# A change to a kernel

A Trainium2 kernel in Tile. Each change is traced through the code before it is run; then its result is given, and at the end why.

## The inputs

From the reference program:

~~~python
D_MODEL = 2048
BATCH = 1
SEQ = 256
DEPTH = 1
HEAD_DIM = 128
N_HEADS_A = 8
N_HEADS_B = 8
D_A = N_HEADS_A * HEAD_DIM
D_B = N_HEADS_B * HEAD_DIM
D_MIX = D_A + D_B
IDX_HEADS = 16
IDX_DIM = 64
DSA_TOPK_MAX = 256
MOBA_BLOCK = 256
MOBA_TOPK_MAX = 3
DSA_Q_CHUNK = 64
MOBA_Q_CHUNK = 16
RMS_EPS = 1e-6
NEG_INF = -1e30
COL_WIDTHS = [D_A, D_A, D_A, D_A,
              IDX_HEADS * IDX_DIM, IDX_DIM, IDX_HEADS,
              D_B, D_B, D_B, D_B]
D_IN = sum(COL_WIDTHS)
COL_SPLITS = [int(s) for s in np.cumsum(COL_WIDTHS)[:-1]]
CHUNK = 64
N_META = 16
D_ATTN = D_MODEL // 2
ATTN_HEADS = D_ATTN // HEAD_DIM
POOL_WINDOWS = (2, 4, 8, 16)
N_POOL_GROUPS = len(POOL_WINDOWS)
D_POOL = D_MODEL // 2
POOL_GROUP_DIM = D_POOL // N_POOL_GROUPS
D_FF = 11 * D_MODEL // 4
CONV_WIDTH = 3
Q_BLOCK = 128
EPS = 1e-6
SPLIT_SIZES = (D_ATTN, D_ATTN, D_ATTN, ATTN_HEADS, D_POOL, D_MODEL, D_MODEL)
SPLIT_IDX = tuple(int(i) for i in np.cumsum(SPLIT_SIZES)[:-1])
def setup_inputs(seed=0):
    out = dict(first_inputs(seed))
    for name, value in second_inputs(seed + 1).items():
        if name != "x":
            out[name + "_2"] = value
    return out
def setup_inputs(seed=0):
    import zlib
    import numpy as np
    out = dict(_drawn_inputs(seed))
    spreads = {}
    factors = {'b_ada': 5.698,
     'g_norm': 4.213,
     'q_norm_a': 8.0,
     'k_norm_a': 8.0,
     'k_norm_idx': 5.832,
     'q_norm_b': 8.0,
     'k_norm_b': 8.0,
     'mix_pre_g_2': 3.045,
     'mix_post_g_2': 13.31,
     'ffn_pre_g_2': 9.49,
     'ffn_conv_b_2': 10.053,
     'ffn_post_g_2': 20.787}
    for name, (base, spread) in spreads.items():
        noise = np.random.default_rng([zlib.crc32(name.encode()), seed]).standard_normal(out[name].shape)
        drawn = base * np.exp(spread * noise) if base else spread * noise
        out[name] = __import__('jax').numpy.asarray(drawn.astype(out[name].dtype))
    for name, factor in factors.items():
        out[name] = (out[name] * factor).astype(out[name].dtype)
    return out
~~~

## The kernel

This version passes the check below. Parts that the changes do not touch are left out, as marked.

~~~python
from contextlib import ExitStack
import numpy as np
import concourse.bass as bass
import concourse.bacc as bacc
import concourse.tile as tile
from concourse import mybir
from concourse._compat import with_exitstack
from concourse.bass_utils import run_bass_kernel_spmd
F32 = mybir.dt.float32
F32R = mybir.dt.float32r
BF16 = mybir.dt.bfloat16
AF = mybir.ActivationFunctionType
ALU = mybir.AluOpType
AX = mybir.AxisListType
PSUM = bass.MemoryType.PSUM
RAW, HI, LO, PAIRS = 8, 4, 4, 44
P = 128
D = 2048
KC = D // P
T = 256
NM = 16
TM = T + NM
Q0 = NM - 2
TQ = TM - Q0
H = 8
IH, ID = 16, 64
TOPK = 64
EPS = 1e-6
FF = 11 * D // 4
NFF = FF // P
NHALF = 2
FH = NFF // NHALF
KS = (3, 4, 4, 5)
KGROUPS = tuple((sum(KS[:j]), n) for j, n in enumerate(KS))
BIG = 1e33
NEG = -1e30
GONE = -3e38
SLOPES = [2.0 ** -(i + 1) for i in range(H)]
WINDOWS = (2, 4, 8, 16)
TMB = [("ka", 1024), ("qa", 0), ("va", 2048), ("kb", 6224), ("qb", 5200)]
C_ZA, C_QI, C_KI, C_VB, C_ZB = 3072, 4096, 5120, 7248, 8272
VEC = {}
def _vec_layout():
    at = 0
    for name, n in (("bada", 48), ("gnorm", 16), ("qna", 1), ("kna", 1), ("kni", 1), ("qnb", 1), ("knb", 1),
                    ("pre", 16), ("bq", 8), ("bk", 8), ("bv", 8), ("bf", 1), ("bu", 8), ("bga", 16), ("bgp", 16),
                    ("psc", 8), ("post", 16), ("fpre", 16), ("cw", 3 * 88), ("cb", 88)):
        VEC[name] = (at, n)
        at += n
    return at
NVEC = _vec_layout()
def pack(inp):
# ... lines 53 to 55 left out
    out["xT"] = a["x"][0].T.reshape(KC, P, T).transpose(1, 0, 2)
    out["metaT"] = a["meta_tokens_2"].T.reshape(KC, P, NM).transpose(1, 0, 2)
    wa = a["w_ada"][0].T.reshape(48, P, 2, 1024)
    out["wada"] = wa.transpose(0, 2, 1, 3)
    def fm(w):
        k, n = w.shape
        t = w.reshape(k // 1024, 8, P, n // P, P)
        return t.transpose(3, 0, 2, 1, 4).reshape(n // P, k // 1024, P, 1024)
    def tk(w):
        k, n = w.shape
        return w.reshape(k // P, P, n // 512, 512).transpose(2, 0, 1, 3)
    w = a["w_in"][0]
    out["w1t"] = np.concatenate([tk(w[:, c:c + 1024]) for _, c in TMB])
    out["w1q"] = tk(w[:, C_QI:C_QI + 1024])
    out["w1i"] = w[:, C_KI:C_KI + 80].reshape(2, 8, P, 80).transpose(0, 2, 1, 3).reshape(2, P, 640)
# ... lines 71 to 87 left out
    out["fpost"] = np.broadcast_to(a["ffn_post_g_2"][0].reshape(4, 1, 512), (4, P, 512))
    vec = np.zeros((P, NVEC), f)
    def put(name, v):
        at, n = VEC[name]
        v = np.asarray(v)
        if v.shape[0] % P == 0:
            vec[:, at:at + n] = v.reshape(n, P).T
        else:
            vec[:v.shape[0], at] = v
    put("bada", a["b_ada"][0])
    put("gnorm", a["g_norm"][0])
    put("qna", a["q_norm_a"][0])
    put("kna", a["k_norm_a"][0])
    put("kni", np.concatenate([a["k_norm_idx"][0]] * 2))
    put("qnb", a["q_norm_b"][0])
    put("knb", a["k_norm_b"][0])
    put("pre", a["mix_pre_g_2"][0])
    put("bq", b[:1024])
    put("bk", b[1024:2048])
    put("bv", b[2048:3072])
    put("bf", b[3072:3080])
    put("bu", b[3080:4104])
    put("bga", b[4104:6152])
    put("bgp", b[6152:])
    put("psc", a["pool_scale_2"][0])
    put("post", a["mix_post_g_2"][0])
    put("fpre", a["ffn_pre_g_2"][0])
    put("cw", a["ffn_conv_w_2"][0].reshape(-1))
    put("cb", a["ffn_conv_b_2"][0])
    out["cT"] = a["c"][0].reshape(KC, P).T
    out["vec"] = vec
    return {k: np.ascontiguousarray(v) for k, v in out.items()}
@with_exitstack
def tile_hybrid_layers(ctx: ExitStack, tc: tile.TileContext, i: dict, out: bass.AP, dbg=None):
    nc = tc.nc
    dbg = dbg or (lambda *a: None)
    cp = ctx.enter_context(tc.tile_pool(name="const", bufs=1))
    wp = ctx.enter_context(tc.tile_pool(name="weights", bufs=1))
    up = ctx.enter_context(tc.tile_pool(name="pairs", bufs=PAIRS))
    sp = ctx.enter_context(tc.tile_pool(name="small", bufs=2))
    pm = ctx.enter_context(tc.tile_pool(name="pm", bufs=4, space=PSUM))
    pS = ctx.enter_context(tc.tile_pool(name="ps", bufs=2, space=PSUM))
    pT = ctx.enter_context(tc.tile_pool(name="pt", bufs=2, space=PSUM))
    keep = tc.keep_in_program_order
    def pair(name, shape=(P, 2, TM), dt=F32):
        return up.tile(list(shape), dt, name=name, tag="pair")
    def bank(name, f=2):
        return pair(name, (P, f, 512 // f))
    def tmp(name):
        return sp.tile([P, TM], F32, name=name, tag="tmp", bufs=4)
    def big(name):
        return sp.tile([P, 432], F32, name=name, tag="big", bufs=4)
    def ps_mm():
        return pm.tile([P, 512], F32, name="mm", tag="mm")
    def ps_s():
        return pS.tile([P, 512], F32, name="sc", tag="s")
    def ps_t():
        return pT.tile([P, 512], F32, name="tp", tag="t")
    def wraw(src, n=1024):
        r_ = wp.tile([P, 1024], F32, name="wr", tag="wr", bufs=RAW)
        d = r_[:, :n]
        if len(src.shape) == 3:
            d = d.rearrange("p (a b) -> p a b", a=src.shape[1])
        nc.sync.dma_start(d, src)
        return r_
    def wload(src, n=1024):
        r_ = wraw(src, n)
        h = wp.tile([P, 1024], F32R, name="wh", tag="wh", bufs=HI)
        lo = wp.tile([P, 1024], F32R, name="wl", tag="wl", bufs=LO)
        nc.scalar.copy(h[:, :n], r_[:, :n])
        nc.vector.tensor_tensor(lo[:, :n], r_[:, :n], h[:, :n].bitcast(F32), op=ALU.subtract)
        return h, lo
    def act_pair():
        t = pair("ap", dt=F32R)
        return t[:, 0, :], t[:, 1, :]
    def split(src, n):
        h, lo = act_pair()
        nc.scalar.copy(h[:, :n], src)
        nc.vector.tensor_tensor(lo[:, :n], src, h[:, :n].bitcast(F32), op=ALU.subtract)
        return h, lo
    def split_scaled(src, col, n):
        h, lo = act_pair()
        nc.scalar.activation(h[:, :n], src, AF.Copy, scale=col)
        nc.vector.scalar_tensor_tensor(lo[:, :n], src, col, h[:, :n].bitcast(F32), op0=ALU.mult, op1=ALU.subtract)
        return h, lo
    def mm3(ps, l, r_, start, stop):
        if len(l) == 1 or len(r_) == 1:
            nc.tensor.matmul(ps, l[-1], r_[-1], start=start, stop=stop)
            return
        nc.tensor.matmul(ps, l[0], r_[0], start=start, stop=False)
        nc.tensor.matmul(ps, l[0], r_[1], start=False, stop=False)
        nc.tensor.matmul(ps, l[1], r_[0], start=False, stop=stop)
    def cut(t, s):
        return tuple(x[:, s] for x in t)
    def fm_chunk(tiles, acts, n, first=0, m=P, off=0):
        ps = ps_mm()
        total = sum(t[1] for t in tiles)
        at = 0
        for src, nk in tiles:
            w = wload(src, nk * m)
            for j in range(nk):
                mm3(ps[:m, :n], cut(w, slice(j * m, (j + 1) * m)), cut(acts[first + at], slice(off, off + n)),
                    at == 0, at == total - 1)
                at += 1
        return ps
    def square(src, n):
        q = tmp("sq")[:, :n]
        nc.scalar.activation(q, src, AF.Square)
        return q
    def sumsq_add(ssum, src, n, first):
        if first:
            nc.scalar.activation(ssum[:, :n], src, AF.Square)
        else:
            nc.vector.tensor_tensor(ssum[:, :n], ssum[:, :n], square(src, n), op=ALU.add)
    def hold_clock(src, n):
        ps = ps_mm()
        for _ in range(n):
            nc.tensor.matmul(ps[:, :src.shape[-1]], ones, src, start=True, stop=True)
    def rsqrt_of(parts, count, n, ps=None, warm=0):
        ps = (ps_t() if ps is None else ps)[:, :n]
        for j, q in enumerate(parts):
            nc.tensor.matmul(ps, ones, q[:, :n], start=j == 0, stop=j == count - 1)
        y = sp.tile([P, TM], F32, name="rinv", tag="rinv", bufs=2)[:, :n]
        v_ = tmp("rv")[:, :n]
        t = tmp("rt")[:, :n]
        nc.scalar.activation(t, ps, AF.Ln, bias=eps, scale=1.0 / D)
        nc.scalar.activation(y, t, AF.Exp, scale=-0.5)
        nc.vector.tensor_scalar(v_, ps, 1.0 / D, EPS, op0=ALU.mult, op1=ALU.add)
        if warm:
            hold_clock(v_, warm)
        nc.vector.tensor_tensor(t, y, y, op=ALU.mult)
        nc.vector.scalar_tensor_tensor(t, t, -0.5, v_, op0=ALU.mult, op1=ALU.mult)
        nc.vector.scalar_tensor_tensor(y, t, 1.5, y, op0=ALU.add, op1=ALU.mult)
        return y
    def warm_ln():
        tc.keep_in_program_order(nc.scalar.preload_act_table_set("natural_log_exp_and_others"))
    def ssum_tile():
        return sp.tile([P, TM], F32, name="ss", tag="ss", bufs=2)
    r = cp.tile([P, KC, TM], F32, name="r")
    vec = cp.tile([P, NVEC], F32, name="vec")
    sc = cp.tile([P, 2, KC], F32, name="sc")
    nc.scalar.dma_start(sc[:, 0, :], i["cT"])
    nc.scalar.preload_act_table_set("exp_and_others")
    for j in range(4):
        nc.sync.dma_start(r[:, 4 * j:4 * j + 4, NM:], i["xT"][:, 4 * j:4 * j + 4, :])
    w00 = []
    for c in (0, 16):
        w00 += [wraw(i["wada"][c, hf]) for hf in range(2)]
        if c == 0:
            nc.sync.dma_start(vec, i["vec"])
    def v(name, j=0, n=1):
        at = VEC[name][0] + j
        return vec[:, at:at + n]
    ones = cp.tile([P, P], F32, name="ones")
    nc.vector.memset(ones, 1.0)
    eps = cp.tile([P, 1], F32, name="eps")
    nc.vector.memset(eps, EPS)
    ident = cp.tile([P, P], F32, name="ident")
    nc.gpsimd.memset(ident, 1.0)
    nc.gpsimd.affine_select(ident, ident, pattern=[[-1, P]], compare_op=ALU.is_equal, fill=0.0, base=0, channel_multiplier=1)
    ps = ps_t()
    for _ in range(5):
        nc.tensor.matmul(ps[:, :P], ones, ones, start=True, stop=True)
    nc.scalar.activation(sc[:, 1, :], sc[:, 0, :], AF.Tanh, scale=0.5)
    nc.vector.scalar_tensor_tensor(sc[:, 1, :], sc[:, 1, :], 1.0, sc[:, 0, :], op0=ALU.add, op1=ALU.mult)
    cB = cp.tile([P, 2, 1024], F32, name="cB")
    for j in range(4):
        ps = ps_mm()
        for q in range(4):
            k = 4 * j + q
            nc.tensor.matmul(ps[:, q * P:q * P + P], sc[:, 1, k:k + 1].to_broadcast([P, P]), ident, start=True, stop=True)
        nc.vector.tensor_scalar(cB[:, j // 2, (j % 2) * 512:(j % 2) * 512 + 512], ps, 0.5, None, op0=ALU.mult)
    neghalf = cp.tile([P, 16], F32, name="neghalf")
    nc.gpsimd.memset(neghalf, -0.5)
    HALF = (slice(0, 128), slice(128, 384))
    dist = pair("dist", (P, 384))
    for b, s in enumerate(HALF):
        n = s.stop - s.start
        nc.gpsimd.iota(dist[:, s], pattern=[[-1, n]], base=128 * b, channel_multiplier=1, allow_small_or_imprecise_dtypes=True)
        nc.gpsimd.affine_select(dist[:, s], dist[:, s], pattern=[[-1, n]], compare_op=ALU.is_ge, fill=BIG, base=128 * b, channel_multiplier=1)
    mod = cp.tile([P, 48], F32, name="mod")
    mpart = cp.tile([P, 48, 3], F32, name="mpart")
    qg = cp.tile([P, 2], F32, name="qg")
    nc.gpsimd.tensor_scalar(mpart[:, :, 2], v("bada", 0, 48), 0.0, None, op0=ALU.add)
    nc.gpsimd.tensor_scalar(mpart[:, 16:32, 2], mpart[:, 16:32, 2], 1.0, None, op0=ALU.add)
    nc.vector.tensor_scalar(qg[:, 0:1], v("qna"), P ** -0.5, None, op0=ALU.mult)
    nc.vector.tensor_scalar(qg[:, 1:2], v("qnb"), P ** -0.5, None, op0=ALU.mult)
    junk = [pair("junk", (P, 1024), BF16) for _ in range(2)]
    def ada(col, ws=None):
        for hf in range(2):
            w = ws.pop(0) if ws else wraw(i["wada"][col, hf])
            nc.vector.tensor_tensor_reduce(junk[hf], w, cB[:, hf, :], 1.0, 0.0, op0=ALU.mult, op1=ALU.add,
                                           accum_out=mpart[:, col, hf:hf + 1])
    def mod_sum(c0, n):
        nc.vector.tensor_reduce(mod[:, c0:c0 + n], mpart[:, c0:c0 + n, :], axis=AX.X, op=ALU.add)
    hA = {}
    RINV = [None]
    def make_h(k):
        x = tmp("xh")[:, :T]
        nc.vector.scalar_tensor_tensor(x, r[:, k, NM:], v("gnorm", k), RINV[0], op0=ALU.mult, op1=ALU.mult)
        nc.vector.tensor_reduce(mod[:, k:k + 17:16], mpart[:, k:k + 17:16, :], axis=AX.X, op=ALU.add)
        h, lo = act_pair()
        nc.scalar.activation(h[:, :T], x, AF.Identity, scale=mod[:, 16 + k:17 + k], bias=mod[:, k:k + 1])
        nc.scalar.activation(x, x, AF.Identity, scale=mod[:, 16 + k:17 + k], bias=mod[:, k:k + 1])
        nc.vector.tensor_tensor(lo[:, :T], x, h[:, :T].bitcast(F32), op=ALU.subtract)
        hA[k] = (h, lo)
    NG = len(KGROUPS)
    acc = {}
    def acc_add(key, ps, g):
        if g == 0 or key in resident:
            acc[key] = bank("acc")
            nc.scalar.copy(acc[key].rearrange("p a b -> p (a b)"), ps)
        else:
            d = acc[key].rearrange("p a b -> p (a b)")
            nc.vector.tensor_tensor(d, ps, d, op=ALU.add)
    def k_tiles(src, k0, n):
        k = k0
        while k < k0 + n:
            m = min(2, k0 + n - k)
            yield [(k + j, j * 512) for j in range(m)], w_at(src, k, m)
            k += m
    def w_at(src, k, m):
        return wload(src[k:k + m].rearrange("a p f -> p a f"), m * 512)
    resident = {("ka", b, hf): None for b in range(2) for hf in range(2)}
    def tm_block(g, nm, b, src, k0, n):
        keys = [(nm, b, hf) for hf in range(2)]
        pss = []
        for hf, key in enumerate(keys):
            if key in resident:
                if g == 0:
                    resident[key] = ps_s() if hf == 0 else ps_t()
                pss.append(resident[key])
            else:
                pss.append(ps_mm())
        for ks, w in k_tiles(src, k0, n):
            for k, o in ks:
                for hf in range(2):
                    first = k == (0 if keys[hf] in resident else k0)
                    last = k == (KC if keys[hf] in resident else k0 + n) - 1
                    mm3(pss[hf], cut(hA[k], slice(hf * 128, hf * 128 + 128)), cut(w, slice(o, o + 512)), first, last)
        for hf, key in enumerate(keys):
            if key not in resident or g == NG - 1:
                acc_add(key, pss[hf], g)
    def quad(g, k0, n):
        pss = {}
        tiles = {}
        out = []
        def begin():
            for b in range(4):
                for hf in range(2):
                    key = (TMB[b // 2][0], b % 2, hf)
                    if key in resident:
                        if g == 0:
                            resident[key] = ps_s() if hf == 0 else ps_t()
                        pss[key] = resident[key]
                    else:
                        pss[key] = ps_mm()
        def load(k):
            m = min(2, k0 + n - k)
            for b in range(4):
                w = w_at(i["w1t"][b], k, m)
                for j in range(m):
                    tiles[b, k + j] = w, j * 512
        def step(k):
            if k == k0:
                begin()
            if (k - k0) % 2 == 0 and (0, k) not in tiles:
                load(k)
            for b in range(4):
                w, o = tiles.pop((b, k))
                for hf in range(2):
                    key = (TMB[b // 2][0], b % 2, hf)
                    mm3(pss[key], cut(hA[k], slice(hf * 128, hf * 128 + 128)), cut(w, slice(o, o + 512)),
                        k == (0 if key in resident else k0), k == (KC if key in resident else k0 + n) - 1)
            if k == k0 + n - 1:
                for key, ps in pss.items():
                    if key not in resident or g == NG - 1:
                        acc_add(key, ps, g)
        return [(1.38 * 4, k, lambda k=k: step(k)) for k in range(k0, k0 + n)], load
    def fq_block(g, b, src, k0, n):
        ws = list(k_tiles(src, k0, n))
        for j in range(2):
            ps = ps_mm()
            for f in (2 * j, 2 * j + 1):
                for ks, w in ws:
                    for k, o in ks:
                        mm3(ps[:, (f % 2) * T:(f % 2) * T + T], cut(w, slice(o + f * P, o + f * P + P)), cut(hA[k], slice(0, T)),
                            k == k0, k == k0 + n - 1)
            acc_add(("qi", 2 * b + j), ps, g)
    def ki_block():
        ps = fm_chunk([(i["w1i"][0], 8), (i["w1i"][1], 8)], hA, T, m=ID + IH)
        t = tmp("ki")
        nc.scalar.copy(t[:ID + IH, :T], ps[:ID + IH, :T])
        tp = ps_mm()
        for hf in range(2):
            nc.tensor.transpose(tp[:, hf * 128:hf * 128 + ID + IH], t[:ID + IH, hf * 128:hf * 128 + 128], ident[:ID + IH, :ID + IH])
        return [tp[:, hf * 128:hf * 128 + ID + IH] for hf in range(2)]
    def group_steps(g):
        k0, n = KGROUPS[g]
        st, load = quad(g, k0, n)
        st += [(1.38 * n, k0 + n - 1, lambda b=b: fq_block(g, b, w1q[b], k0, n)) for b in range(2)]
        st += [(1.38 * n, k0 + n - 1, lambda b=b: tm_block(g, TMB[b // 2][0], b % 2, i["w1t"][b], k0, n)) for b in range(4, 10)]
        return st, load
    def ada_steps(k):
        def last():
            ada(16 + k)
            make_h(k)
        return [lambda: ada(k), last]
    def run(steps, ahead, at):
        for cost, k, f in steps:
            while ahead and (ahead[0][0] < at + cost or ahead[0][1] <= k):
                ahead.pop(0)[2]()
            f()
            at += cost
        return at
    w1q = [i["w1q"][b] for b in range(2)]
    warm_ln()
    sqs = []
    for j in range(8):
        q = bank("sq")
        nc.scalar.activation(q, r[:, 2 * j:2 * j + 2, NM:], AF.Square)
        if j >= 4 and j % 2 == 1:
            nc.vector.tensor_tensor(sqs[-1], sqs[-1], q, op=ALU.add)
        else:
            sqs.append(q)
    nsum = [q[:, j, :] for q in sqs for j in range(2)]
    RINV[0] = rsqrt_of(nsum, len(nsum), T)
    for c in (0, 16):
        ada(c, w00)
    make_h(0)
    groups = [group_steps(g) for g in range(NG)]
    groups[0][1](0)
    ahead = []
    t = 0
    for g in range(NG - 1):
        k0, n = KGROUPS[g + 1]
        length = 16.6 * KGROUPS[g][1]
        a = (5.5 * KGROUPS[g][1] if g == 0 else 5.5 * (KGROUPS[g][1] - 1))
        z = length + 5.5 * (n - 1) - 9
        ahead += [(t + a + (z - a) * (j + e / 2) / (n - 0.5), k0 + j, f) for j in range(n) for e, f in enumerate(ada_steps(k0 + j))]
        t += length
    ahead = [(0, k, f) for k in range(1, KS[0]) for f in ada_steps(k)] + ahead
    at = 0
    for g in range(NG - 1):
        at = run(groups[g][0], ahead, at)
        if g == 0:
            keep(nc.sync.dma_start(r[:, :, :NM], i["metaT"]))
    heads = {}
    def head_norm(key, gain):
        nss = sp.tile([P, 16], F32, name="nss", bufs=2)
        nrs = sp.tile([P, 16], F32, name="nrs", bufs=2)
        for blk in range(2):
            for f in range(2):
                a = acc[key, blk, f].rearrange("p a b -> p (a b)")
                for h in range(4):
                    sqt = tmp("sq")
                    at = blk * 8 + f * 4 + h
                    nc.scalar.activation(sqt[:, :P], a[:, h * P:h * P + P], AF.Square, accum_out=nss[:, at:at + 1])
        nc.vector.tensor_scalar(nss, nss, 1.0 / P, EPS, op0=ALU.mult, op1=ALU.add)
        nc.gpsimd.tensor_tensor(nrs, nss, neghalf, op=ALU.pow)
        for blk in range(2):
            av = [acc[key, blk, f].rearrange("p a b -> p (a b)").rearrange("p (h d) -> p h d", h=4) for f in range(2)]
            for f in range(2):
                at = blk * 8 + f * 4
                nc.vector.tensor_tensor(av[f], av[f], nrs[:, at:at + 4, None].to_broadcast([P, 4, P]), op=ALU.mult)
            for pr in range(2):
                t = ps_t()
                for h in range(2):
                    for f in range(2):
                        nc.tensor.transpose(t[:, h * T + f * 128:h * T + f * 128 + 128], av[f][:, 2 * pr + h, :], ident)
                d = bank("hT")
                nc.scalar.activation(d.rearrange("p a b -> p (a b)"), t, AF.Copy, scale=gain)
                heads[key, 4 * blk + 2 * pr] = d[:, 0, :]
                heads[key, 4 * blk + 2 * pr + 1] = d[:, 1, :]
    at = run(groups[NG - 1][0][:KS[-1]], ahead, at)
    steps = [f for _, _, f in groups[NG - 1][0][KS[-1]:]]
    head_norm("ka", v("kna"))
    kiw = ki_block()
    kq = pair("kq", (P, 2, 2, ID))
    wix = sp.tile([P, 2, IH], F32, name="wix", bufs=1)
    kss = sp.tile([P, 2], F32, name="kss", bufs=1)
    krs = sp.tile([P, 2], F32, name="krs", bufs=1)
    for hf in range(2):
        sqt = tmp("sq")
        nc.scalar.activation(sqt[:, :ID], kiw[hf][:, :ID], AF.Square, accum_out=kss[:, hf:hf + 1])
        nc.scalar.activation(wix[:, hf, :], kiw[hf][:, ID:ID + IH], AF.Copy, scale=IH ** -0.5)
    nc.vector.tensor_scalar(kss, kss, 1.0 / ID, EPS, op0=ALU.mult, op1=ALU.add)
    nc.gpsimd.tensor_tensor(krs, kss, neghalf[:, :2], op=ALU.pow)
    for hf in range(2):
        for j in range(2):
            nc.vector.tensor_scalar(kq[:, hf, j, :], kiw[hf][:, :ID], krs[:, hf:hf + 1], None, op0=ALU.mult)
    kiT = pair("kiT", (P, T))
    def ki_transpose():
        tp = ps_t()
        for hf in range(2):
            nc.tensor.transpose(tp[:, hf * 128:hf * 128 + 128], kq[:, hf].rearrange("p a b -> p (a b)"), ident)
        nc.scalar.activation(kiT, tp[:, :T], AF.Copy, scale=v("kni"))
    score = pair("score", (P, 384))
    def index_head(hh):
        b = ID * (hh % 2)
        ch = hh // 2
        qt = acc["qi", ch // 2][b:b + ID, ch % 2, :]
        L = ps_s()
        nc.tensor.matmul(L[:, 0:128], qt[:, 0:128], kiT[b:b + ID, 0:128], start=True, stop=True)
        nc.tensor.matmul(L[:, 128:384], qt[:, 128:256], kiT[b:b + ID, :], start=True, stop=True)
        rl = big("rl")
        nc.scalar.activation(rl[:, :384], L[:, :384], AF.Relu, scale=ID ** -0.5)
        for hf, s in enumerate(HALF):
            w = wix[:, hf, hh:hh + 1]
            if hh == 0:
                nc.vector.tensor_scalar(score[:, s], rl[:, s], w, None, op0=ALU.mult)
            else:
                nc.vector.scalar_tensor_tensor(score[:, s], rl[:, s], w, score[:, s], op0=ALU.mult, op1=ALU.add)
    distm = pair("distm", (P, 384))
    m8 = sp.tile([P, 2, 8], F32, name="m8", bufs=1)
    def topk_start():
        for b, s in enumerate(HALF):
            nc.gpsimd.affine_select(score[:, s], score[:, s], pattern=[[-1, s.stop - s.start]], compare_op=ALU.is_ge, fill=NEG,
                                    base=128 * b, channel_multiplier=1)
    def topk_round():
        for hf, s in enumerate(HALF):
            nc.vector.max(m8[:, hf, :], score[:, s])
            nc.vector.match_replace(score[:, s], m8[:, hf, :], score[:, s], GONE)
    def topk_end():
        nc.vector.tensor_scalar(distm, score, -2e38, BIG, op0=ALU.is_gt, op1=ALU.mult)
        nc.vector.tensor_tensor(distm, distm, dist, op=ALU.add)
    gate_cols = list(range(32, 48))
    def next_gate():
        if gate_cols:
            ada(gate_cols.pop(0))
    for s_ in steps[:2]:
        s_()
# ... lines 520 to 524 left out
        for _ in range(4):
# ... lines 526 to 541 left out
    def silu2(z, src):
        n = src.shape[-1]
        t = bank("th").rearrange("p a b -> p (a b)")[:, :n]
        nc.scalar.activation(t, src, AF.Tanh, scale=0.5)
        nc.vector.scalar_tensor_tensor(z, t, 1.0, src, op0=ALU.add, op1=ALU.mult)
    def z_chunk(zi):
        ps = fm_chunk([(i["w1z"][zi, 0], 8), (i["w1z"][zi, 1], 8)], hA, T)
        if zi % 2 == 0:
            zt[zi // 2] = bank("z")
        silu2(zt[zi // 2][:, zi % 2, :], ps[:, :T])
    yA = {}
    def attn1(hh, qk, kk, vk, bias, at):
        q, k = heads[qk, hh], heads[kk, hh]
        va = [acc[vk, hh // 4, f].rearrange("p a b -> p (a b)")[:, (hh % 4) * P:(hh % 4) * P + P] for f in range(2)]
        S = ps_s()
        nc.tensor.matmul(S[:, 0:128], q[:, 0:128], k[:, 0:128], start=True, stop=True)
        nc.tensor.matmul(S[:, 128:384], q[:, 128:256], k, start=True, stop=True)
        bt = sp.tile([P, 384], F32, name="bt", tag="bt", bufs=2)
        nc.scalar.activation(bt, bias, AF.Copy, scale=-SLOPES[hh])
        ns, p = big("ns"), big("p")
        mx = sp.tile([P, 3], F32, name="mx", tag="mx", bufs=3)
        sm = sp.tile([P, 3], F32, name="sm", tag="sm", bufs=3)
        rs = sp.tile([P, 3], F32, name="rs", tag="rs", bufs=3)
        for hf, s in enumerate(HALF):
            nc.vector.tensor_tensor_reduce(ns[:, s], S[:, s], bt[:, s], -1.0, 3e38,
                                           op0=ALU.add, op1=ALU.min, accum_out=mx[:, hf:hf + 1])
        for hf, s in enumerate(HALF):
            nc.scalar.activation(p[:, s], ns[:, s], AF.Exp, scale=-1.0, bias=mx[:, hf:hf + 1], accum_out=sm[:, hf:hf + 1])
        nc.vector.reciprocal(rs[:, :2], sm[:, :2])
        for hf, s in enumerate(HALF):
            nc.vector.tensor_scalar(p[:, s], p[:, s], rs[:, hf:hf + 1], None, op0=ALU.mult)
        t = ps_t()
        for j in range(3):
            nc.tensor.transpose(t[:, j * 128:j * 128 + 128], p[:, j * 128:j * 128 + 128], ident)
        pt = big("pt")
        nc.scalar.copy(pt[:, :384], t[:, :384])
        y = ps_t()
        nc.tensor.matmul(y[:, 0:128], va[0], pt[:, 0:128], start=True, stop=True)
        nc.tensor.matmul(y[:, 128:256], va[0], pt[:, 128:256], start=True, stop=False)
        nc.tensor.matmul(y[:, 128:256], va[1], pt[:, 256:384], start=False, stop=True)
        z = zt[at // 2][:, at % 2, :]
        nc.vector.scalar_tensor_tensor(z, y[:, :T], 0.5, z, op0=ALU.mult, op1=ALU.mult)
# ... lines 584 to 589 left out
    for b in range(2):
        pss = [ps_mm() for _ in range(2)]
        for a, (ks, w) in enumerate(k_tiles(i["w1v"][b], 0, KC)):
            for k, o in ks:
                for hf in range(2):
                    mm3(pss[hf], cut(hA[k], slice(hf * 128, hf * 128 + 128)), cut(w, slice(o, o + 512)), k == 0, k == KC - 1)
            if a % 2 == 1:
                hh = b * 4 + a // 2
                attn1(hh, "qa", "ka", "va", distm, hh)
            next_gate()
        for hf in range(2):
            acc_add(("vb", b, hf), pss[hf], 0)
    for zi in range(8):
        z_chunk(8 + zi)
# ... lines 604 to 611 left out
    for part in range(2):
        for f in range(KC):
            ps = fm_chunk([(i["wout"][f, part], 8)], yA, T, first=8 * part)
            nc.vector.scalar_tensor_tensor(r[:, f, NM:], ps[:, :T], mod[:, 32 + f:33 + f], r[:, f, NM:],
                                           op0=ALU.mult, op1=ALU.add)
            if part == 0 and f == 0:
                attn1(7, "qb", "kb", "vb", dist, 15)
            if part == 1:
# ... lines 620 to 622 left out
                if f == KC - 2:
                    warm_ln()
    dbg("r1", r)
    rinv = rsqrt_of((ss, square(r[:, KC - 1, :], TM)), 2, TM)
    mask = pair("mask", (P, 432))
    nc.gpsimd.memset(mask, 0.0)
    for s, n, base in ((0, 144, 16), (144, 272, 144), (416, 16, 14)):
        nc.gpsimd.affine_select(mask[:, s:s + n], mask[:, s:s + n], pattern=[[-1, n]], compare_op=ALU.is_ge, fill=NEG,
                                base=base, channel_multiplier=1)
    def proj(ch, n, off):
        ps = fm_chunk([(i["w2"][ch, 0], 8), (i["w2"][ch, 1], 8)], rg, n, off=off)
        t = tmp("pj")
        nc.vector.tensor_tensor(t[:, :n], ps[:, :n], rinv[:, off:off + n], op=ALU.mult)
        return t
    bqs = cp.tile([P, 8], F32, name="bqs")
    nc.vector.tensor_scalar(bqs, v("bq", 0, 8), P ** -0.5, None, op0=ALU.mult)
    fl = [pair("fl", (8, TM)) for j in range(3)]
    def forget():
        psf = fm_chunk([(i["w2f"].rearrange("p k f -> p (k f)"), 16)], rg, TM, m=8)
        nc.vector.tensor_tensor(fl[0], psf[:8, :TM], rinv[:8, :], op=ALU.mult)
        nc.vector.tensor_scalar(fl[0], fl[0], v("bf")[:8], -1.0, op0=ALU.add, op1=ALU.mult)
        nc.vector.scalar_tensor_tensor(fl[1], fl[0], -1.0, fl[0], op0=ALU.mult, op1=ALU.max)
        nc.scalar.activation(fl[2], fl[1], AF.Exp, scale=-1.0)
        nc.scalar.activation(fl[1], fl[2], AF.Ln, bias=1.0)
        nc.vector.scalar_tensor_tensor(fl[2], fl[0], 0.0, fl[1], op0=ALU.max, op1=ALU.add)
        cur, nxt, s = 2, 0, 1
        while s < TM:
            nc.vector.tensor_copy(fl[nxt][:, :s], fl[cur][:, :s])
            nc.vector.tensor_tensor(fl[nxt][:, s:], fl[cur][:, s:], fl[cur][:, :TM - s], op=ALU.add)
            cur, nxt = nxt, (1 if nxt == 0 else 0)
            s *= 2
        n2 = pair("n2", (8, 416))
        nc.vector.tensor_copy(n2[:, :144], fl[cur][:, :144])
        nc.vector.tensor_copy(n2[:, 144:], fl[cur])
        bd = pair("bd", (8, 8, 16))
        nc.vector.tensor_tensor(bd, ident[:8, :8, None].to_broadcast([8, 8, 16]), fl[cur][:, None, :16].to_broadcast([8, 8, 16]), op=ALU.mult)
        ps = ps_s()
        nc.tensor.matmul(ps[:2, :P], ones[:8, :2], bd.rearrange("p a b -> p (a b)"), start=True, stop=True)
        m2 = cp.tile([2, P], F32, name="mask2")
        nc.vector.tensor_tensor(m2.rearrange("p (a b) -> p a b", a=8), ps[:2, :P].rearrange("p (a b) -> p a b", a=8),
                                mask[:2, None, 416:432].to_broadcast([2, 8, 16]), op=ALU.add)
        n2h, n2l = (pair("n2p", (8, 416), F32R) for _ in range(2))
        nc.scalar.copy(n2h, n2)
        nc.vector.tensor_tensor(n2l, n2, n2h.bitcast(F32), op=ALU.subtract)
        return (n2h, n2l), m2
    ao = {}
    def qkv(h):
        qk = pair("qk")
        q, k = qk[:, 0, :], qk[:, 1, :]
        t = proj(h, TQ, Q0)
        nc.scalar.activation(q[:, :TQ], t[:, :TQ], AF.Identity, scale=P ** -0.5, bias=bqs[:, h:h + 1])
        t = proj(8 + h, TM, 0)
        nc.scalar.activation(k, t, AF.Identity, bias=v("bk", h))
        t = proj(16 + h, TM, 0)
        vv = tmp("vv")
        nc.scalar.activation(vv, t, AF.Identity, bias=v("bv", h))
        tp = ps_t()
        nc.tensor.transpose(tp[:, 0:128], vv[:, 16:144], ident)
        nc.tensor.transpose(tp[:, 128:256], vv[:, 144:272], ident)
        nc.tensor.transpose(tp[:16, 256:384], vv[:, 0:16], ident)
        vt = pair("vt", (P, 384))
        nc.scalar.copy(vt[:, :256], tp[:, :256])
        nc.scalar.copy(vt[:16, 256:384], tp[:16, 256:384])
        return q, k, vt
    REGS = ((P, slice(2, 130), slice(0, 144), 144), (P, slice(130, 258), slice(144, 416), 272),
            (2, slice(0, 2), slice(416, 432), 16))
    def attn2(h, q, k, vt):
        S = ps_s()
        sel = one8[:, h:h + 1].to_broadcast([8, P])
        mx = sp.tile([P, 3], F32, name="mx", tag="mx", bufs=3)
        sm = sp.tile([P, 3], F32, name="sm", tag="sm", bufs=3)
        rs = sp.tile([P, 3], F32, name="rs", tag="rs", bufs=3)
        ns, p = big("ns"), big("p")
        nc.tensor.matmul(S[:, :416], sel, ncum2[0], start=True, stop=False)
        nc.tensor.matmul(S[:, :416], sel, ncum2[1], start=False, stop=False)
        nc.tensor.matmul(S[:, 0:144], q[:, 2:130], k[:, :144], start=False, stop=False)
        nc.tensor.matmul(S[:, 144:416], q[:, 130:258], k, start=False, stop=True)
        nc.tensor.matmul(S[:2, 416:432], q[:, 0:2], k[:, :16], start=True, stop=True)
        for j, (m, qs, ks, n) in enumerate(REGS):
            b = mask[:m, ks] if j < 2 else mask2[:, 16 * h:16 * h + 16]
            nc.vector.tensor_tensor_reduce(ns[:m, ks], S[:m, ks], b, -1.0, 3e38,
                                           op0=ALU.add, op1=ALU.min, accum_out=mx[:m, j:j + 1])
        for j, (m, qs, ks, n) in enumerate(REGS):
            nc.scalar.activation(p[:m, ks], ns[:m, ks], AF.Exp, scale=-1.0, bias=mx[:m, j:j + 1], accum_out=sm[:m, j:j + 1])
        nc.vector.reciprocal(rs[:, :2], sm[:, :2])
        nc.vector.reciprocal(rs[:2, 2:3], sm[:2, 2:3])
        for j, (m, qs, ks, n) in enumerate(REGS):
            nc.vector.tensor_scalar(p[:m, ks], p[:m, ks], rs[:m, j:j + 1], None, op0=ALU.mult)
        t1 = ps_t()
        nc.tensor.transpose(t1[:, 0:128], p[:, 16:144], ident)
        nc.tensor.transpose(t1[:, 128:256], p[:, 160:288], ident)
        nc.tensor.transpose(t1[:, 256:384], p[:, 288:416], ident)
        t2 = ps_t()
        nc.tensor.transpose(t2[:16, 0:2], p[:2, 416:432], ident[:2, :2])
        nc.tensor.transpose(t2[:16, 2:130], p[:, 0:16], ident)
# ... lines 718 to 720 left out
        q2 = sp.tile([16, TQ], F32, name="q2", tag="q2", bufs=1)
        nc.scalar.copy(q2, t2[:16, :TQ])
        y = ps_t()
        nc.tensor.matmul(y[:, 0:258], vt[:16, 256:384], q2, start=True, stop=False)
        nc.tensor.matmul(y[:, 2:258], vt[:, 0:128], q1[:, 0:256], start=False, stop=False)
        nc.tensor.matmul(y[:, 130:258], vt[:, 128:256], q1[:, 256:384], start=False, stop=True)
        ao[h] = split(y[:, :TQ], TQ)
    one8 = cp.tile([8, 8], F32R, name="one8")
    nc.scalar.copy(one8, ident[:8, :8])
    ncum2, mask2 = forget()
    prev = None
    for h in range(H):
        cur_h = (h,) + qkv(h)
        if prev is not None:
            attn2(*prev)
        prev = cur_h
    u = {}
    dd = {}
    win = [pair("win", (P, NM + TM)) for j in range(2)]
    for t in win:
        nc.vector.memset(t[:, :NM], 0.0)
    def pool_window(j):
        w = WINDOWS[j // 2]
        uj = tmp("u")
        t = proj(24 + j, TM, 0)
        nc.scalar.activation(uj, t, AF.Identity, bias=v("bu", j))
# ... lines 747 to 760 left out
    def pool_out(hf):
        w = wload(i["wpool"][hf])
        banks = [ps_s(), ps_s(), ps_t(), ps_t()]
        for g in range(2):
            for o in range(2):
                ps = banks[2 * g + o]
                for k in range(2):
                    c = (g * 2 + k) * 256 + o * P
                    mm3(ps[:, :TQ], cut(w, slice(c, c + P)), cut(dd[hf * 4 + g * 2 + k], slice(0, TQ)), k == 0, k == 1)
                j = hf * 4 + g * 2 + o
                po[j] = split_scaled(ps[:, :TQ], v("psc", j), TQ)
# ... lines 772 to 778 left out
    hb = cp.tile([P, 32], F32, name="hb")
    nc.vector.tensor_scalar(hb, v("bga", 0, 32), 0.5, None, op0=ALU.mult)
    def gate_tanh(f, j):
        t = proj(32 + 16 * j + f, TQ, Q0)
        if f % 2 == 0:
            gm[f // 2, j] = pair("gm")
        nc.scalar.activation(gm[f // 2, j][:, f % 2, :TQ], t[:, :TQ], AF.Tanh, scale=0.5, bias=hb[:, 16 * j + f:16 * j + f + 1])
    def gated(f, j, ps):
        g = gm[f // 2, j][:, f % 2, :TQ]
        nc.vector.scalar_tensor_tensor(g, g, 1.0, ps[:, :TQ], op0=ALU.add, op1=ALU.mult)
    def pooled(f):
        gated(f, 1, fm_chunk([(i["wpo"][f, 0], 8)], po, TQ))
# ... lines 791 to 812 left out
        ps = fm_chunk([(i["wo2"][f, 0], 8), (i["wo2"][f, 1], 8)], mx2, TQ)
# ... lines 814 to 822 left out
    rinv = rsqrt_of((ss, last), 2, TQ, warm=3)
    def post(k0, n):
        m, rr = mg[k0 // 2][:, k0 % 2:k0 % 2 + n, :TQ], r[:, k0:k0 + n, Q0:]
        keep(nc.vector.tensor_tensor(m, m, rinv[:, None, :].to_broadcast([P, n, TQ]), op=ALU.mult))
        keep(nc.vector.tensor_tensor(rr, m, rr, op=ALU.add))
    todo = []
    for k0, n in ((0, 1), (1, 1)) + tuple((k, 2) for k in range(2, KC, 2)):
# ... lines 830 to 840 left out
    def up_first():
        pss = [ps_s(), ps_s(), ps_t(), ps_t()]
        for a in range(8):
            w = wload(i["wup0"][a])
            for j in range(2):
                k = 2 * a + j
                for f in range(4):
                    o = j * 512 + f * P
                    mm3(pss[f][:, :TQ], cut(w, slice(o, o + P)), cut(rg[k], slice(0, TQ)), k == 0, k == KC - 1)
        return pss
    pss = up_first()
    ups = {}
    def up_chunk(j, e):
        ch = 2 * (j - 2) + e
        return fm_chunk([(i["wup"][ch, 0], 8), (i["wup"][ch, 1], 8)], rg, TQ)
# ... lines 856 to 859 left out
        last = square(r[:, KC - 1, Q0:], TQ)
# ... lines 861 to 863 left out
    rinv = rsqrt_of((ss, last), 2, TQ, ps_mm())
    gg = {}
    def conv(ps, ch):
        a = tmp("ca")
        nc.vector.tensor_tensor(a[:, :TQ], ps[:, :TQ], rinv, op=ALU.mult)
        o = big("co")[:, :T]
        nc.scalar.activation(o, a[:, 2:TQ], AF.Identity, scale=v("cw", 2 * 88 + ch), bias=v("cb", ch))
        nc.vector.scalar_tensor_tensor(o, a[:, 1:TQ - 1], v("cw", 88 + ch), o, op0=ALU.mult, op1=ALU.add)
        nc.vector.scalar_tensor_tensor(o, a[:, 0:T], v("cw", ch), o, op0=ALU.mult, op1=ALU.add)
        return o
    def pair_out(j, og, ov):
        nc.scalar.activation(og, og, AF.Gelu_apprx_tanh)
        nc.vector.tensor_tensor(og, og, ov, op=ALU.mult)
        gg[j] = split(og, T)
# ... lines 878 to 882 left out
    fss = sp.tile([P, 2, 4], F32, name="fss", bufs=1)
    fms = sp.tile([P, 2], F32, name="fms", bufs=1)
    frs = sp.tile([P, 2], F32, name="frs", bufs=1)
    def order(n):
        if n == 1:
            return [(hf, 0, e) for e in range(2) for hf in range(2)]
        return [(hf, q, e) for hf in range(2) for q in range(n) for e in range(2)]
    def down_end(hf, fb, between=lambda: None):
        o = ffa[hf, fb]
        nc.vector.tensor_tensor(o, pss[hf], o, op=ALU.add)
        sq = flat(bank("sqo"))
        nc.scalar.activation(sq, o, AF.Square, accum_out=fss[:, hf, fb:fb + 1])
        between()
        nc.vector.tensor_tensor(o, o, gain[fb], op=ALU.mult)
    def residual_T(*fbs):
        for fb in fbs:
            for hf in range(2):
                t = ps_t()
                for q in range(4):
                    nc.tensor.transpose(t[:, q * P:q * P + P], r[:, 4 * fb + q, NM + hf * P:NM + hf * P + P], ident)
                rT[hf, fb] = flat(bank("rT"))
                nc.scalar.copy(rT[hf, fb], t)
    def flat(t):
        return t.rearrange("p a b -> p (a b)")
# ... lines 907 to 931 left out
    def finish(hf, fb):
        o = ffa[hf, fb]
        keep(nc.vector.scalar_tensor_tensor(o, o, frs[:, hf:hf + 1], rT[hf, fb], op0=ALU.mult, op1=ALU.add))
        (nc.sync, nc.scalar)[fb % 2].dma_start(out[hf * P:hf * P + P, fb * 512:fb * 512 + 512], o)
    def fnorm(hf):
        m = fms[:, hf:hf + 1]
        keep(nc.vector.tensor_reduce(m, fss[:, hf, :], axis=AX.X, op=ALU.add))
        keep(nc.vector.tensor_scalar(m, m, 1.0 / D, EPS, op0=ALU.mult, op1=ALU.add))
        nc.gpsimd.tensor_tensor(frs[:, hf:hf + 1], m, neghalf[:, :1], op=ALU.pow)
# ... lines 941 to 946 left out
def build(arrays, dbg=None):
    nc = bacc.Bacc("TRN2", target_bir_lowering=False, num_devices=1)
    ins = {k: nc.dram_tensor(f"in_{k}_dram", a.shape, F32, kind="ExternalInput").ap() for k, a in arrays.items()}
    out = nc.dram_tensor("out_0_dram", (T, D), F32, kind="ExternalOutput").ap()
    with tile.TileContext(nc, schedule_with_timeline_sim=True) as tc:
        tile_hybrid_layers(tc, ins, out, dbg=(lambda n, t: dbg(nc, n, t)) if dbg else None)
    return nc
def kernel(**inputs):
    arrays = pack(inputs)
    nc = build(arrays)
    res = run_bass_kernel_spmd(nc, [{f"in_{k}_dram": a for k, a in arrays.items()}], core_ids=[0])
    o = res.results[0]["out_0_dram"]
    return np.ascontiguousarray(np.asarray(o).reshape(1, T, D))
~~~

## The check

Each version is built for the chip and then run in the instruction-level simulator with its race detector on. The run must end, and the outputs must be finite and agree with the reference within bounds. A version can fail by a data race, a semaphore race, a deadlock, NaN or inf, wrong values, a read of memory that it has not written, or a refusal by the build. The simulator fills memory that was never written with NaN and refuses most reads of bytes that still belong to an earlier tile. Tile gives a tile its slot at its first write; tiles of one tag take their slots in the order in which the code first writes them, while other ready work may be reordered; a deadlock over slots is found when the kernel is built. The race detector takes semaphore waits and drains, with what follows from them, as order. Queue order serves between TensorE's matmuls and transposes, except in the row-tile case below; on another engine it does not order a compute instruction's write after an earlier compute instruction's read, whatever the distance. It also counts as data races, when nothing orders them, two engines on one PSUM bank and 32-partition quadrant, reads included; two matmuls from different row tiles of one tiling mode into one bank and quadrant; and two Pool instructions in which different Q7 cores both read or both write the same 16 partitions, the cores being counted from each operand's start partition. A wait on an engine's compute instruction covers its earlier compute instructions. Most reads of SBUF or PSUM bytes last written under another tensor's name are refused, padding included.

## Change 1, to the kernel above

~~~diff
--- before.py
+++ after.py
@@ -1,4 +1,4 @@
-from contextlib import ExitStack
+from contextlib import ExitStack, contextmanager
 import numpy as np
 import concourse.bass as bass
 import concourse.bacc as bacc
@@ -129,6 +129,18 @@
     pS = ctx.enter_context(tc.tile_pool(name="ps", bufs=2, space=PSUM))
     pT = ctx.enter_context(tc.tile_pool(name="pt", bufs=2, space=PSUM))
     keep = tc.keep_in_program_order
+    @contextmanager
+    def in_order(*engines):
+        traced = nc.cur_bb.bb.instructions
+        n0 = len(traced)
+        yield
+        last = {}
+        for x in traced[n0:]:
+            if x.engine in engines:
+                if x.engine in last:
+                    tc.add_manual_dep(x, last[x.engine].name, mybir.DependencyInfo(
+                        mybir.DependencyClass.NoSync, mybir.DependencyReason.DATA), reason="in_order")
+                last[x.engine] = x
     def pair(name, shape=(P, 2, TM), dt=F32):
         return up.tile(list(shape), dt, name=name, tag="pair")
     def bank(name, f=2):
@@ -230,11 +242,12 @@
     nc.scalar.preload_act_table_set("exp_and_others")
     for j in range(4):
         nc.sync.dma_start(r[:, 4 * j:4 * j + 4, NM:], i["xT"][:, 4 * j:4 * j + 4, :])
+    nvec = VEC["gnorm"][0] + VEC["gnorm"][1]
     w00 = []
     for c in (0, 16):
         w00 += [wraw(i["wada"][c, hf]) for hf in range(2)]
         if c == 0:
-            nc.sync.dma_start(vec, i["vec"])
+            nc.sync.dma_start(vec[:, :nvec], i["vec"][:, :nvec])
     def v(name, j=0, n=1):
         at = VEC[name][0] + j
         return vec[:, at:at + n]
@@ -282,15 +295,19 @@
         nc.vector.tensor_reduce(mod[:, c0:c0 + n], mpart[:, c0:c0 + n, :], axis=AX.X, op=ALU.add)
     hA = {}
     RINV = [None]
-    def make_h(k):
+    def scaled(k):
         x = tmp("xh")[:, :T]
         nc.vector.scalar_tensor_tensor(x, r[:, k, NM:], v("gnorm", k), RINV[0], op0=ALU.mult, op1=ALU.mult)
+        return x
+    def make_h(k, x=None):
+        x = scaled(k) if x is None else x
         nc.vector.tensor_reduce(mod[:, k:k + 17:16], mpart[:, k:k + 17:16, :], axis=AX.X, op=ALU.add)
         h, lo = act_pair()
         nc.scalar.activation(h[:, :T], x, AF.Identity, scale=mod[:, 16 + k:17 + k], bias=mod[:, k:k + 1])
         nc.scalar.activation(x, x, AF.Identity, scale=mod[:, 16 + k:17 + k], bias=mod[:, k:k + 1])
         nc.vector.tensor_tensor(lo[:, :T], x, h[:, :T].bitcast(F32), op=ALU.subtract)
         hA[k] = (h, lo)
+        return x
     NG = len(KGROUPS)
     acc = {}
     def acc_add(key, ps, g):
@@ -328,6 +345,11 @@
         for hf, key in enumerate(keys):
             if key not in resident or g == NG - 1:
                 acc_add(key, pss[hf], g)
+    hX, whole = {}, {}
+    def whole_weights(k):
+        for b in (2, 3):
+            whole[b, k] = bank("wn").rearrange("p a b -> p (a b)")
+            nc.sync.dma_start(whole[b, k], i["w1t"][b, k])
     def quad(g, k0, n):
         pss = {}
         tiles = {}
@@ -345,15 +367,22 @@
         def load(k):
             m = min(2, k0 + n - k)
             for b in range(4):
+                if (b, k) in tiles or (g == 0 and k < 2 and b > 1):
+                    continue
                 w = w_at(i["w1t"][b], k, m)
                 for j in range(m):
                     tiles[b, k + j] = w, j * 512
         def step(k):
             if k == k0:
                 begin()
-            if (k - k0) % 2 == 0 and (0, k) not in tiles:
+            if (k - k0) % 2 == 0:
                 load(k)
             for b in range(4):
+                if (b, k) in whole:
+                    for hf in range(2):
+                        ps = pss[TMB[b // 2][0], b % 2, hf]
+                        nc.tensor.matmul(ps, hX[k][:, hf * 128:hf * 128 + 128], whole[b, k], start=k == k0, stop=k == k0 + n - 1)
+                    continue
                 w, o = tiles.pop((b, k))
                 for hf in range(2):
                     key = (TMB[b // 2][0], b % 2, hf)
@@ -390,8 +419,9 @@
         return st, load
     def ada_steps(k):
         def last():
+            x = scaled(k)
             ada(16 + k)
-            make_h(k)
+            hX[k] = make_h(k, x)
         return [lambda: ada(k), last]
     def run(steps, ahead, at):
         for cost, k, f in steps:
@@ -401,22 +431,44 @@
             at += cost
         return at
     w1q = [i["w1q"][b] for b in range(2)]
-    warm_ln()
-    sqs = []
-    for j in range(8):
-        q = bank("sq")
-        nc.scalar.activation(q, r[:, 2 * j:2 * j + 2, NM:], AF.Square)
-        if j >= 4 and j % 2 == 1:
-            nc.vector.tensor_tensor(sqs[-1], sqs[-1], q, op=ALU.add)
-        else:
-            sqs.append(q)
-    nsum = [q[:, j, :] for q in sqs for j in range(2)]
-    RINV[0] = rsqrt_of(nsum, len(nsum), T)
-    for c in (0, 16):
-        ada(c, w00)
-    make_h(0)
+    DVE, ACT, PE = nc.vector.engine, nc.scalar.engine, nc.tensor.engine
     groups = [group_steps(g) for g in range(NG)]
-    groups[0][1](0)
+    with in_order(DVE, ACT):
+        warm_ln()
+        sqs = []
+        for j in range(8):
+            q = bank("sq")
+            nc.scalar.activation(q, r[:, 2 * j:2 * j + 2, NM:], AF.Square)
+            if j >= 4 and j % 2 == 1:
+                nc.vector.tensor_tensor(sqs[-1], sqs[-1], q, op=ALU.add)
+            else:
+                sqs.append(q)
+        ps = ps_t()
+        nsum = [q[:, j, :] for q in sqs for j in range(2)]
+        for j, q in enumerate(nsum):
+            nc.tensor.matmul(ps[:, :T], ones, q, start=j == 0, stop=j == len(nsum) - 1)
+        for _ in range(12):
+            keep(nc.tensor.matmul(ps[:, T:], ones, nsum[0], start=True, stop=True))
+        y, v_, t = (tmp(n)[:, :T] for n in ("rinv", "rv", "rt"))
+        nc.scalar.activation(t, ps[:, :T], AF.Ln, bias=eps, scale=1.0 / D)
+        nc.scalar.activation(y, t, AF.Exp, scale=-0.5)
+        nc.scalar.activation(t, y, AF.Square)
+        ada(0, w00)
+        nc.vector.tensor_scalar(v_, ps[:, :T], 1.0 / D, EPS, op0=ALU.mult, op1=ALU.add)
+        nc.vector.scalar_tensor_tensor(t, t, -0.5, v_, op0=ALU.mult, op1=ALU.mult)
+        RINV[0] = pair("rinv1", (P, T))
+        nc.vector.scalar_tensor_tensor(RINV[0], t, 1.5, y, op0=ALU.add, op1=ALU.mult)
+        x0 = scaled(0)
+        ada(16, w00)
+        groups[0][1](0)
+        hX[0] = make_h(0, x0)
+        whole_weights(0)
+        for e in ada_steps(1):
+            e()
+        whole_weights(1)
+        for e in ada_steps(2):
+            e()
+        nc.sync.dma_start(vec[:, nvec:], i["vec"][:, nvec:])
     ahead = []
     t = 0
     for g in range(NG - 1):
@@ -426,7 +478,6 @@
         z = length + 5.5 * (n - 1) - 9
         ahead += [(t + a + (z - a) * (j + e / 2) / (n - 0.5), k0 + j, f) for j in range(n) for e, f in enumerate(ada_steps(k0 + j))]
         t += length
-    ahead = [(0, k, f) for k in range(1, KS[0]) for f in ada_steps(k)] + ahead
     at = 0
     for g in range(NG - 1):
         at = run(groups[g][0], ahead, at)
~~~

### Trace

1. The hunks in order.
- The imports gain `contextmanager`. `in_order` adds NoSync edges between successive instructions of one engine inside a block.
- The load of `vec` is cut at `nvec`. Only `vec[:, :nvec]` is loaded early.
- `make_h` is divided into `scaled` (tag "tmp") and the rest, and now returns `x`.
- `whole_weights` fills tiles of tag "pair" by DMA with raw fp32 weights for blocks 2 and 3.
- `quad.load` skips some blocks. `quad.step` uses one fp32 matmul for whole weights.
- `ada_steps` stores `hX[k]`.
- The prologue is rewritten: an inline rsqrt, 12 filler matmuls on `ps[:, T:]`, `rinv1` in a pair slot, early steps for k = 1 and 2, and then the load of `vec[:, nvec:]`.
- The `ahead` prefix for k = 1..2 is removed.

2. `in_order`. `tc.add_manual_dep(x, last[x.engine].name, ...)` links each instruction of DVE or ACT to the preceding traced one on that engine. Could the edges form a cycle? Both ends follow the traced program order, as data dependences do. A cycle would therefore need a slot wait pointing backwards, which the slot counts in step 4 must exclude.

3. The cut in `vec`. Offsets from `_vec_layout`: bada 0..47, gnorm 48..63, qna 64, kna 65, kni 66, qnb 67, knb 68, pre from 69. So `nvec = 48 + 16 = 64`, and the first DMA writes columns 0..63 only. Who reads column 64 or above before the second DMA is traced?
- `nc.gpsimd.tensor_scalar(mpart[:, :, 2], v("bada", 0, 48), ...)` reads 0..47, which are written.
- `scaled(k)` reads `v("gnorm", k)`, columns 48..63, written.
- `nc.vector.tensor_scalar(qg[:, 0:1], v("qna"), P ** -0.5, ...)` reads column 64.
- `nc.vector.tensor_scalar(qg[:, 1:2], v("qnb"), P ** -0.5, ...)` reads column 67.

The two `qg` lines stand between the `mpart` lines and `junk`. They lie in the unshown stretch between the hunk at 230 and the hunk at 282, so the diff leaves them in place. The other write, `nc.sync.dma_start(vec[:, nvec:], i["vec"][:, nvec:])`, comes at the end of the `with in_order(DVE, ACT)` block, after `ada_steps(2)`. In program order it follows the `qg` reads.

Does anything make these reads wait for that DMA? Dependences are taken from the trace order: a read followed by a write of the same bytes is a write-after-read, so the DMA waits on the reads, not the reverse. No earlier instruction writes `vec[:, 64]`: `vec` comes from the "const" pool with bufs=1, there is no memset of it, and its only writers are the two DMAs. Both reads therefore take bytes that were never written, on every schedule. The slot itself is assigned, because columns 0..63 are written earlier under that name.

4. Slots of "tmp" (4): `rinv`, `rv`, `rt` take 0, 1, 2 and `x0` takes 3. `scaled(1)` takes the slot of `y`, whose last read is the `rinv1` line, earlier in order. `scaled(2)` takes that of `v_`, also finished. `hX[0]` and `hX[1]` keep their slots until the matmuls of steps 0 and 1. The first remaining `ahead` entry is for k = 3, at time 5.5 * 3 = 16.5 (g = 0), while the `quad` steps of group 0 cost 5.52 each. Steps 0 and 1 are thus traced first (0 to 5.52, then to 11.04), and no slot wait turns backwards here.

Slots of "wr" (8): four for `w00`, then two from `groups[0][1](0)` (b = 0, 1 only), then four for k = 1. Numbers 9 and 10 reuse the first two, which `ada(0, w00)` has already read. This closes.

5. `load` and `step` by hand, with KS[0] = 3.
- The early `load(0)` has m = 2 and loads b = 0, 1, storing tiles (0,0), (0,1), (1,0), (1,1). Step 0 calls `load(0)` again: b = 0, 1 are present and b = 2, 3 meet `g == 0 and k < 2 and b > 1`, so nothing repeats.
- Step 1 does not load. Blocks 0 and 1 pop tiles; blocks 2 and 3 use `whole[2, 1]` and `whole[3, 1]`.
- Step 2 has m = 1, loads all four blocks and pops all four. No KeyError.

In the last group (k0 = 11, n = 5), no `whole` key exists for k = 11..15, so the old path runs. Blocks 2 and 3 are "qa", not in `resident`, so `start=k == k0` agrees with the old formula. `hX[k]` is an fp32 [128, 256] tile and `whole` is [128, 512] fp32, so the output is one bank.

6. The filler matmuls. The sum occupies `ps[:, :256]`; the 12 fillers write `ps[:, 256:]` with start=True. The Trainium skill on PSUM says `first_mm` clears the bits of the whole bank but not the data. The sum's last matmul precedes the fillers, so cleared bits damage nothing. Do ACT and DVE read the bank while TensorE writes it? `AF.Ln` on `ps[:, :T]` is traced after the fillers, and Tile serialises one tile's bank between two engines. ACT's Ln against DVE's `tensor_scalar` on the same bank is covered by the same tracking.

7. `rinv1` is written by the last `scalar_tensor_tensor` before `scaled(0)` reads it. `eps` and `ones` are set earlier by memset. Each `whole` tile is written by its DMA before the matmul reads it. The pair growth is five tiles in a pool whose total use cannot be formed here because of omitted lines.

8. What the unwritten reads do: the simulator's fill there is NaN, so `qg` would be NaN if the read were let through, and any later use of `qg` would carry it on. The uses of `qg` are in omitted lines. The fault is met already at the read, before any such use. Later readers such as `v("kna")` and `v("kni")` are traced after the second DMA and are ordered.

9. Weighing. Steps 2 and 4 to 7 close. Step 3 does not: the `qg` lines read columns 64 and 67 of `vec` ahead of their only write, on every schedule, and Tile orders the DMA behind them. It is early and certain. The forecast is a refused read of never-written memory; the less likely form is the same fault reported as NaN.

Verdict before the run: it reads memory that it has not written, or goes out of bounds (chance of passing: 4 in 100).

### Result

The version read memory that it had not written, or went out of bounds.

~~~text
RuntimeError: Attempt to read data for sbuf tensor vec_77 (id: 7) accessed memory that's uninitialized
~~~

## Trying a fix

Step 3 found this fault: `vec_77` is the tile `vec`, and the uninitialized bytes are columns 64 and 67, read by the two `qg` lines. With `nvec` at 64, the early load stops short. A repair must put `qna` through `qnb` in that load, so the cut belongs at 68.

~~~diff
--- before.py
+++ after.py
@@ -243,5 +243,5 @@
     for j in range(4):
         nc.sync.dma_start(r[:, 4 * j:4 * j + 4, NM:], i["xT"][:, 4 * j:4 * j + 4, :])
-    nvec = VEC["gnorm"][0] + VEC["gnorm"][1]
+    nvec = VEC["qnb"][0] + VEC["qnb"][1]
     w00 = []
     for c in (0, 16):
~~~

The early DMA now writes columns 0 to 67, so both `qg` reads follow a write, as do the `bada` and `gnorm` reads. The late DMA takes the rest, disjoint from it; its printed readers are traced later. The tile sizes and slot counts do not change, and the build already got through. The remaining risk is a fault that the early stop hid, in the fillers, the fp32 products or a left-out line; the trace found none. Chance of passing: 90 in 100.

The patched version passed the check.

The run confirms that the missing early columns were the only fault the check met; the patched version was not run on a chip. The patch cures it. It gives up four columns of the late load, which move to the early one. "A repair must put `qna` through `qnb` in that load" is false: moving both `qg` lines behind the late load is another place to mend, which no run tested.

## Why change 1 failed

The rule, that a version can fail by reading bytes that it has not written, comes from the check. Tile makes a later write wait for the earlier reads, so the late load could not supply them. Before the change, `nc.sync.dma_start(vec, i["vec"])` wrote all columns first.

On a chip (not run) both `qg` columns would be computed from whatever SBUF held, because the code has no earlier write; that harms the result if the left-out lines use `qg`, as its name suggests.

The trace in hindsight. Step 3 decided it, and it holds.

Step 4 is false in "`scaled(1)` takes the slot of `y`" and "`scaled(2)` takes that of `v_`". Slots go by first write, the writes run `t`, `y`, `v_`, `x0`, and `v_` is the first of them to be read for the last time, so `scaled(1)` succeeds `v_` and `scaled(2)` succeeds `t` or `y`. "`rinv`, `rv`, `rt` take 0, 1, 2" has the same fault: the order is rt, rinv, rv. Its conclusion stands, since `t` and `y` are last read by the `rinv1` line and `v_` before it.

The patched version, which keeps the slots, fillers and `quad` changes, settles the doubts of steps 2, 4, 5 and 6 in the check, and the pair total that step 7 left open. Step 8 leaves the uses of `qg` to left-out lines.

To carry over. When one load of a packed constant tile is split into an early and a late part, list every column range read before the late part, in program order, and check that each lies below the cut.
